# A change to a kernel

A Trainium2 kernel in raw Bass. Each change is traced through the code before it is run; then its result is given, and at the end why.

## The inputs

From the reference program:

~~~python
D_MODEL = 1024
BATCH = 1
SEQ = 2048
DEPTH = 1
MLA_HEADS = 4
QK_NOPE_DIM = 128
QK_ROPE_DIM = 64
QK_DIM = QK_NOPE_DIM + QK_ROPE_DIM
V_HEAD_DIM = 128
Q_LORA_RANK = 512
KV_LORA_RANK = 256
MLA_WIDTH = MLA_HEADS * V_HEAD_DIM
ROPE_THETA = 10000.0
Q_BLOCK = 128
POOL_WINDOWS = (2, 4, 8, 16)
POOL_GROUPS = len(POOL_WINDOWS)
POOL_WIDTH = D_MODEL - MLA_WIDTH
POOL_GROUP_DIM = POOL_WIDTH // POOL_GROUPS
MIX_WIDTH = MLA_WIDTH + POOL_WIDTH
IN_SPLITS = (Q_LORA_RANK, KV_LORA_RANK, QK_ROPE_DIM, MLA_WIDTH, POOL_WIDTH, POOL_WIDTH)
IN_WIDTH = sum(IN_SPLITS)
RMS_EPS = 1e-6
LN_EPS = 1e-5
N_META = 16
MIX_WIDTH_2 = D_MODEL
ATTN_WIDTH = MIX_WIDTH_2 // 2
HGRN_WIDTH = MIX_WIDTH_2 - ATTN_WIDTH
ATTN_HEADS = 8
ATTN_HEAD_DIM = ATTN_WIDTH // ATTN_HEADS
KV_RANK = 128
IDX_HEADS = 4
IDX_DIM = 64
TOPK_MAX = 256
HGRN_EXPAND = 128
HGRN_HEADS = HGRN_WIDTH // HGRN_EXPAND
HGRN_CHUNK = 64
REL_BUCKETS = 32
REL_MAX_DIST = 128
DN_ALPHA = (2 * DEPTH) ** 0.25
EPS = 1e-6
def setup_inputs(seed=0):
    out = dict(first_inputs(seed))
    for name, value in second_inputs(seed + 1).items():
        if name != "x":
            out[name + "_2"] = value
    return out
def setup_inputs(seed=0):
    import zlib
    import numpy as np
    out = dict(_drawn_inputs(seed))
    spreads = {}
    factors = {'q_norm_g': 8.0,
     'w_uq': 3.011,
     'kv_norm_g': 8.0,
     'pool_scale': 3.042,
     'ln_b': 2.718,
     'meta_tokens_2': 7.056,
     'rel_bias_2': 8.0,
     'kv_norm_g_2': 8.0,
     'hgrn_norm_g_2': 2.89,
     'ln_b_2': 2.676}
    for name, (base, spread) in spreads.items():
        noise = np.random.default_rng([zlib.crc32(name.encode()), seed]).standard_normal(out[name].shape)
        drawn = base * np.exp(spread * noise) if base else spread * noise
        out[name] = __import__('jax').numpy.asarray(drawn.astype(out[name].dtype))
    for name, factor in factors.items():
        out[name] = (out[name] * factor).astype(out[name].dtype)
    return out
~~~

## The kernel

This version passes the check below. Parts that the changes do not touch are left out, as marked.

~~~python
import concourse.bass as bass
import numpy as np
from concourse import mybir
from contextlib import ExitStack
D = 1024
S = 2048
P = 128
KC = D // P
TB = 512
G = S // TB
NB = S // P
BG = TB // P
H1 = 4
QR, KVR = 512, 256
ROPE = 64
QK_DIM = 192
RMS_EPS, LN_EPS = 1e-6, 1e-5
ALPHA = 2.0 ** 0.25
POOL_W = (2, 4, 8, 16)
HALO = 16
META = 16
H2, DH2 = 8, 64
HI = 4
TOPK = 256
H3 = 4
LEVELS = (64, 32, 16, 8, 4, 2, 1)
NEAR = 2 * P
# ... lines 28 to 30 left out
RING = 6
SLOTS = 4
# ... lines 33 to 53 left out
QUAD = 32
PARTS = P // QUAD
# ... lines 56 to 71 left out
    for st in mla_steps(g):
# ... lines 73 to 79 left out
def query_tiles(g):
# ... lines 81 to 90 left out
    yield from [("u", g, j) for j in range(4)]
    yield from [("q_nope", g, h) for h in range(H1)]
# ... lines 93 to 100 stand in the diff
META_TILES = ([("t5_row",), ("m_c",), ("m_c_sq",), ("m_v",), ("m_kh",), ("1mean", G - 1)] + [("m_f", h) for h in range(H3)] + [("1var", G - 1)]
# ... lines 102 to 140 left out
    st, after = plain[n], plain[n + 1]
# ... lines 142 to 149 left out
    for n, st in enumerate(plain):
# ... lines 151 to 167 left out
    kind, g = step[0], step[1]
# ... lines 169 to 180 left out
    if kind in ("2square", "2scale", "2store", "begun", "range", "bracket", "round", "ranked", "h_inverse"):
# ... lines 182 to 195 left out
def prob_tiles(i):
    return -(-(i + 1) // BG)
# ... lines 198 to 210 left out
PAIRS = H2 // 2
# ... lines 212 to 249 left out
    for st in attention_steps(g):
# ... lines 251 to 283 left out
        for step in second_steps(g):
# ... lines 285 to 287 left out
    return tiles
# ... lines 289 to 294 stand in the diff
        return ("w_in_kv", name[2])
    if kind == "krope":
        return ("w_in_kv", 2)
    if kind in ("xq", "gate_a", "u", "gate_b"):
# ... lines 299 to 308 stand in the diff
        return ("w_in2", SECOND_CHUNKS["c"])
    if kind == "m_f":
        return ("w_in2", SECOND_CHUNKS["f"] + name[1])
# ... lines 312 to 319 stand in the diff
            out.append((("w_uv",) + name[1:2], "w_uv", 0, name if name[0] == "m_v" else ("v2", name[1], BG - 1)))
# ... lines 321 to 325 left out
def program(nc, A, out_t):
    f32, bf16, i32 = mybir.dt.float32, mybir.dt.bfloat16, mybir.dt.int32
    ALU, ACT, AX = mybir.AluOpType, mybir.ActivationFunctionType, mybir.AxisListType
    u8, u16 = mybir.dt.uint8, mybir.dt.uint16
# ... lines 330 to 337 stand in the diff
            return ctx.enter_context(nc.semaphore(name))
        def alloc(stack, name, shape, dt=f32):
            return stack.enter_context(nc.sbuf_tensor(name, shape, dt))
        ring = [alloc(ctx, f"weights{i}", [P, KC * P]) for i in range(SLOTS)]
# ... lines 342 to 344 left out
        eps = alloc(ctx, "eps", [P, 2])
        even_odd = [alloc(ctx, f"group_{n}", [P, KC, TB]) for n in ("even", "odd")]
        y_all = alloc(ctx, "y_all", [P, KC, TB])
# ... lines 348 to 355 stand in the diff
        one = ExitStack()
# ... lines 357 to 359 left out
        q_nope = alloc(one, "q_nope", [P, H1, TB])
        q_rope = alloc(one, "q_rope", [P, H1, TB // 2])
        lat = alloc(one, "lat", [P, 4, TB])
        turns = alloc(one, "turns", [P, 2, TB])
# ... lines 364 to 371 left out
        mask = alloc(one, "mask", [P, 2, S], bf16)
# ... lines 373 to 385 left out
        bias = alloc(two, "bias", [P, H2, NEAR])
        state = alloc(two, "state", [P, H3, P])
        index = alloc(two, "index", [P, 2 * S])
        sel = alloc(two, "sel", [P, 2, S], bf16)
# ... lines 390 to 419 left out
        INDEX_END = 2 * S - 5 * P
        c_g = index[:, INDEX_END:INDEX_END + TB]
# ... lines 422 to 426 left out
        def probs_of(g, u, e):
            n = keys_of(BG * g + u // PAIRS)
            if g == 0:
                at = (u % 4) * 1024 + e * TB
                return index[:, at:at + n]
            if g == 1:
                y_flat = y_all[:, 0:4, :].rearrange("p k t -> p (k t)")
                of, at = ((index, S), (y_flat, 0) if u < PAIRS else (probs, S), (probs, 0))[u % 3]
# ... lines 435 to 442 left out
        def x_of(g):
# ... lines 444 to 449 stand in the diff
            return y_of(g)[:, 2:4, :]
        def near_of(g):
            return x_of(g)[:, 0:4, :].rearrange("p k t -> p (k t)").rearrange("p (h n) -> p h n", h=H2)
        def index_of(i):
            g, b = i // BG, i % BG
            n = keys_of(i)
            at = keys_of(i - 1) if b % 2 else 0
# ... lines 457 to 468 left out
        banks = [ctx.enter_context(nc.psum_tensor(f"bank{i}", [P, TB], f32)) for i in range(RING)]
        o_acc = [ctx.enter_context(nc.psum_tensor(f"o_acc{i}", [P, TB], f32)) for i in range(2)]
        tile_ready = sem("tile_ready")
        drained = [sem(f"drained{i}") for i in range(RING)]
        w_here = [sem(f"w_here{i}") for i in range(SLOTS)]
# ... lines 474 to 483 left out
        k_normed = sem("k_normed")
        q_normed = sem("q_normed")
# ... lines 486 to 494 left out
        y1_made = sem("y1_made")
        centred = sem("centred")
        squared = sem("squared")
        scaled = sem("scaled")
# ... lines 499 to 503 left out
        std_read = sem("std_read")
        c_normed = sem("c_normed")
# ... lines 506 to 513 left out
        h_free = sem("h_free")
# ... lines 515 to 527 left out
        row_max2 = sem("row_max2")
# ... lines 529 to 534 left out
        y2_made = sem("y2_made")
# ... lines 536 to 539 left out
        tail_centred = sem("tail_centred")
        tail_scaled = sem("tail_scaled")
        sum_step = sem("sum_step")
        ln_summed = sem("ln_summed")
# ... lines 544 to 549 stand in the diff
            def step(eng, ins):
                count[0] += 1
                ins.then_inc(semaphore, 1)
                eng.wait_ge(semaphore, count[0])
            return step
        def wait_x(eng, g, before):
            eng.wait_ge(x_here[g % 2], 32 * (before + 1 - (g % 2 == 0)))
# ... lines 557 to 568 stand in the diff
        def unit_no(g, u):
            return len(mla_units(0)) * g + u
        def by_quarter(ap):
# ... lines 572 to 603 stand in the diff
                wait_tile(eng, "2var", g - 1)
            else:
                wait_tile(eng, "1var", G - 1)
# ... lines 607 to 620 left out
        def _(sp):
# ... lines 622 to 630 left out
            sent = 0
            for name, arr, idx, _ in STREAM:
# ... lines 633 to 636 left out
                if name[0] == "xq" and name[2] == 0:
                    if name[1] == 0:
                        wait_tile(sp, "krope", G - 2)
                        load_x(0, A["x_t"])
                if name[0] == "1out" and name[2] == 0 and name[1] + 1 < G:
                    if name[1] == 0:
                        wait_tile(sp, "krope", G - 1)
# ... lines 644 to 651 stand in the diff
                    sp.wait_ge(stored, 16 * (G - 1))
                    load_x(0, x1_t)
                if name[0] == "2out" and name[2] == 0:
                    if name[1] + 1 < G:
                        if name[1] == 0:
                            sp.wait_ge(stored, 16 * G)
# ... lines 658 to 663 left out
                if name[0] == "f" and name[2] == 2 and name[1] + 1 < G:
                    of = slice(name[1] * TB, (name[1] + 1) * TB)
                    wait_drained(sp, "ki", name[1])
                    sp.dma_start(ki_rows[:, of], ki[:, of]).then_inc(ki_stored, 16)
                if name[0] == "2out" and name[2] == 4 and name[1] + 1 < G:
                    sp.wait_ge(ki_stored, 16 * (name[1] + 1))
                    sp.wait_ge(y2_made, BG * (name[1] + 1))
                    sp.dma_start(ki[:, 0:(name[1] + 1) * TB], ki_rows[:, 0:(name[1] + 1) * TB]).then_inc(ki_loaded, 16)
                if sent == SLOTS:
                    for dst, const in first_constants:
# ... lines 674 to 681 stand in the diff
                    sp.dma_start(vec[:], A["vec"]).then_inc(vec_here, 16)
            for c in range(KC):
                sp.wait_ge(x_out, 2 * G + c)
                sp.dma_start(out_t[:, c, (G - 1) * TB:], x_of(G - 1)[:, c, :]).then_inc(stored2, 16)
            sp.wait_ge(stored2, 16 * (G - 1 + KC))
        def wait_mid(eng, g, r, half):
# ... lines 688 to 700 left out
        def _(pool):
            step = counter(pool_step)
            sum_of = counter(sum_step)
# ... lines 704 to 712 stand in the diff
                ins.then_inc(ln_summed, 1)
# ... lines 714 to 736 left out
            def halve_half(g, r, half):
                bs = halves_of(g)[half]
                of = slice(bs[0], bs[-1] + 1)
                seen, part, taken, base = counts[:, of, r], brk[:, 2, of], brk[:, 3, of], brk[:, 4, of]
# ... lines 741 to 749 left out
                halve_of(pool, pool.tensor_tensor(taken, taken, steps_[:, of, r], ALU.mult))
                pool.tensor_tensor(mids[:, of, r + 1], taken, base, ALU.add).then_inc(half_mid_made[half], 1)
# ... lines 752 to 762 stand in the diff
                sum_query_squares(g)
                if g > 0:
                    sum_squares("1", g - 1, sq_view(probs))
                for j in range(4):
                    wait_drained(pool, "u", g, j)
                    step(pool, pool.tensor_copy(u_in[:, j, 0:HALO], halo[:, j, :]))
                    src = u_in[:, j, :]
                    for s in range(j + 1):
# ... lines 771 to 777 left out
                        src = dst
                    ins.then_inc(win_summed, 1)
# ... lines 780 to 785 stand in the diff
            sum_squares("1", G - 1, y_all)
            for g in range(G):
# ... lines 788 to 806 left out
                for b in range(BG):
# ... lines 808 to 811 left out
                    for h in range(H2):
                        if b > 0:
# ... lines 814 to 819 stand in the diff
            step = counter(act_step)
# ... lines 821 to 825 left out
            def latents(tag, g, features, sq, gain, before, at=0):
                for j in features:
# ... lines 828 to 836 left out
                    elif j == 0 and before is not None:
                        wait_tile(act, *before)
                    drains(A_(lat[:, at + j, :], bank(tag, g, j)[:], ACT.Copy, scale=vec[:, gain + j:gain + j + 1]), tag, g, j)
            def root(name, width, e, free=None):
# ... lines 841 to 847 stand in the diff
                def kv_latents(a, features):
                    latents("kv", a, features, prob_t, VEC["kv_g"], ("v", a - 2, BG - 1) if a > 1 else None, 2 * (a % 2))
                if g == 0:
# ... lines 851 to 857 stand in the diff
                    latents("xq", 0, range(1), y_of(0), VEC["q_g"], None)
# ... lines 859 to 865 left out
            def gain_and_store(tag, g, dst, signal):
                gain, shift = (VEC["ln_g"], VEC["ln_b"]) if tag == "1" else (VEC["ln_g2"], VEC["ln_b2"])
                act.wait_ge(scaled, g + 1 + (0 if tag == "1" else G))
                for c in range(KC):
                    ins = A_(x_of(g)[:, c, :], x_of(g)[:, c, :], ACT.Identity, scale=vec[:, gain + c:gain + c + 1],
                             bias=vec[:, shift + c:shift + c + 1])
# ... lines 872 to 876 left out
            for g in range(G):
# ... lines 878 to 884 left out
                for j in range(4):
                    wait_tile(act, "gate_a", g, j)
                    drains(A_(gate[:, j, :], bank("gate_a", g, j)[:], ACT.Silu), "gate_a", g, j)
                if g > 0:
                    gain_and_store("1", g - 1, x1_t, stored)
                for j in range(4):
                    wait_tile(act, "u", g, j)
                    drains(A_(u_in[:, j, HALO:], bank("u", g, j)[:], ACT.Copy), "u", g, j)
                for h in range(H1):
                    wait_tile(act, "q_nope", g, h)
                    drains(A_(q_nope[:, h, :], bank("q_nope", g, h)[:], ACT.Copy), "q_nope", g, h)
                for j in range(4):
                    wait_tile(act, "gate_b", g, j)
                    drains(A_(y_of(g)[:, 4 + j, :], bank("gate_b", g, j)[:], ACT.Silu), "gate_b", g, j)
# ... lines 899 to 942 left out
                    wait_tile(act, "index", i, c, h)
# ... lines 944 to 971 left out
            for g in range(G):
                he = he_of(g)
                for st in second_steps(g):
# ... lines 975 to 1017 left out
                    elif kind == "c":
                        wait_tile(act, *st)
                        step(act, A_(o_sb[:], bank(*st)[:], ACT.Square))
                        drains(A_(c_g, bank(*st)[:], ACT.Copy, scale=vec[:, VEC["kv_g2"]:VEC["kv_g2"] + 1]), *st)
# ... lines 1022 to 1028 stand in the diff
                    elif kind == "qa":
                        wait_tile(act, *st)
                        drains(A_(qa[:, st[2], :], bank(*st)[:], ACT.Copy, scale=DH2 ** -0.5), *st)
# ... lines 1032 to 1074 left out
                        wait_tile(act, "p2_t", i, 2 * p + e, c)
# ... lines 1076 to 1109 left out
        def _(dve):
# ... lines 1111 to 1156 left out
            def wide(ap, n):
                return ap.unsqueeze(1).broadcast_to([P, n, TB])
# ... lines 1159 to 1164 left out
                step(dve, V.tensor_reduce(same[:, c * QUAD:(c + 1) * QUAD], ident[:].rearrange("p (c n) -> p n c", n=QUAD), AX.X, ALU.add))
# ... lines 1166 to 1174 stand in the diff
                    wait_tile(dve, "k_nope", g, h)
# ... lines 1176 to 1180 left out
            def bias_of(n):
                scale = -QK_DIM ** -0.5
# ... lines 1183 to 1188 left out
                for c in range(PARTS):
                    at = 16 + PARTS * (n % 2)
                    V.tensor_tensor(stat[c * QUAD:(c + 1) * QUAD, at:at + PARTS], both[0:QUAD, :], third[0:QUAD, :],
                                    ALU.min).then_inc(row_max, 1)
            for g in range(G):
                rope_args(G + g, g)
                if g > 0:
# ... lines 1196 to 1203 stand in the diff
                    rotate("q_rope", g, pair)
# ... lines 1205 to 1213 left out
                for j, w in enumerate(POOL_W):
                    dve.wait_ge(win_summed, 4 * g + j + 1)
                    src, u = u_sum[:, j % 2, HALO:], u_in[:, j, HALO:]
# ... lines 1217 to 1220 left out
                for j in range(4):
                    wait_tile(dve, "mix", g, j)
                    wait_drained(dve, "gate_b", g, j)
                    ps = VEC["pool_scale"] + j
                    drains(V.scalar_tensor_tensor(out=y_of(g)[:, 4 + j, :], in0=bank("mix", g, j)[:], scalar=vec[:, ps:ps + 1],
                                                  in1=y_of(g)[:, 4 + j, :], op0=ALU.mult, op1=ALU.mult), "mix", g, j)
                units = mla_units(g)
                dve.wait_ge(pool_step, POOL_STEPS * (g + 1))
                if g == 0:
                    for r in range(PARTS):
                        mask_of(0, r)
                for st in mla_steps(g):
                    kind = st[0]
# ... lines 1234 to 1266 left out
                    elif kind == "blend":
                        i = st[1]
                        at = (i % BG) * P
                        wait_tile(dve, "share1_t", i)
                        share = o_sb[:].rearrange("p (h t) -> p h t", h=H1)
                        drains(V.tensor_tensor(share, bank("share1_t", i)[:].rearrange("p (h t) -> p h t", h=H1),
                                               gate[:, :, at:at + P], ALU.mult), "share1_t", i)
                        wait_drained(dve, "share1_t", i)
# ... lines 1275 to 1280 stand in the diff
            wait_tile(dve, "t5_row")
            step(dve, V.tensor_copy(stat[0:H2, 40:41], bank("t5_row")[0:H2, 0:1]))
            drains(V.tensor_scalar(t5_row, bank("t5_row")[0:H2, 0:3 * P], stat[0:H2, 40:41], None, ALU.subtract), "t5_row")
# ... lines 1284 to 1471 left out
            for g in range(G):
                he, ha, near = he_of(g), ha_of(g), near_of(g)
                for st in second_steps(g):
# ... lines 1475 to 1483 left out
                    elif kind == "begun":
# ... lines 1485 to 1489 left out
                            wait_drained(dve, "hq", g, 2 * pair + e)
# ... lines 1491 to 1499 stand in the diff
                            step(dve, V.tensor_copy(ki[e * DH2:(e + 1) * DH2, g * TB:(g + 1) * TB], bank(*st)[0:DH2, :]))
# ... lines 1501 to 1574 left out
                for st in attention_steps(g):
# ... lines 1576 to 1597 left out
                            wait_tile(dve, "p2_t", before, 2 * q + 1, prob_tiles(before) - 1)
# ... lines 1599 to 1603 left out
                            wait_tile(dve, "s2", i, h, c)
                            if c == len(chunks):
                                dve.wait_ge(near_made, H2 * i + h + 1)
                            drains(V.tensor_tensor_reduce(out=probs_of(g, u, e)[:, at:at + wide_], in0=bank("s2", i, h, c)[:, 0:wide_],
                                                          in1=add, scale=1.0, scalar=-HUGE, op0=ALU.add, op1=ALU.max,
                                                          accum_out=mx[:, h, 1 + c:2 + c]), "s2", i, h, c)
# ... lines 1610 to 1638 left out
                    elif kind == "blend":
# ... lines 1640 to 1644 left out
                        drains(V.tensor_tensor(share, bank("share_t", i)[:].rearrange("p (j t) -> p j t", j=PAIRS),
                                               gate[:, :, b * P:(b + 1) * P], ALU.mult), "share_t", i)
                        wait_drained(dve, "share_t", i)
# ... lines 1648 to 1667 stand in the diff
            done = [0]
# ... lines 1669 to 1693 stand in the diff
                    ins = M(bank(*name)[part, :], ring[n % SLOTS][:, k * P + part.start:k * P + part.stop], rhs[:, k, :],
                            start=(k < 2), stop=(k >= chunks - 2))
                ins.then_inc(tile_ready, 1)
# ... lines 1697 to 1744 left out
            for g in range(G):
# ... lines 1746 to 1780 left out
                for st in mla_steps(g):
# ... lines 1782 to 1815 left out
                    elif kind == "share":
# ... lines 1817 to 1819 left out
                        M(bank("share1_t", i)[:], ones[:], spread_1.rearrange("p n q -> p (n q)"), start=True, stop=True)\
# ... lines 1821 to 1834 stand in the diff
                claim(*name)
                for k in range(KC):
                    ins = M(bank(*name)[:, 0:META], w[:, k * P:(k + 1) * P], x_meta[:, k, :], start=(k == 0), stop=(k == KC - 1))
                ins.then_inc(tile_ready, 1)
# ... lines 1839 to 1892 left out
            for g in range(G):
# ... lines 1894 to 1999 left out
                for st in attention_steps(g):
# ... lines 2001 to 2038 left out
                            ins = nc.tensor.transpose(bank("p2_t", i, h, c)[:, (k % BG) * P:(k % BG + 1) * P],
                                                      probs_of(g, u, e)[:, k * P:(k + 1) * P], ident[:])
# ... lines 2041 to 2070 left out
                    elif kind == "shares":
                        i = st[1]
                        pe.wait_ge(shares_made, i + 1)
                        claim("share_t", i)
# ... lines 2075 to 2084 stand in the diff
def tiled(w, cols):
# ... lines 2086 to 2104 left out
    for pair in range(2):
# ... lines 2106 to 2134 left out
        "w_out2": np.stack([tiled(np.asarray(inp["w_out_2"])[0], c * P + ar(P)) for c in range(KC)]),
# ... lines 2136 to 2153 left out
        "w_out": np.stack([tiled(np.asarray(inp["w_out"]), c * P + ar(P)) for c in range(KC)]),
# ... lines 2155 to 2168 left out
~~~

## The check

Each version is built for the chip and then run in the instruction-level simulator with its race detector on. The run must end, and the outputs must be finite and agree with the reference within bounds. A version can fail by a data race, a semaphore race, a deadlock, NaN or inf, wrong values, a read of memory that it has not written, or a refusal by the build. The simulator fills memory that was never written with NaN and refuses most reads of bytes that still belong to an earlier tile. The race detector takes semaphore waits and drains, with what follows from them, as order. Queue order serves between TensorE's matmuls and transposes, except in the row-tile case below; on another engine it does not order a compute instruction's write after an earlier compute instruction's read, whatever the distance. It also counts as data races, when nothing orders them, two engines on one PSUM bank and 32-partition quadrant, reads included; two matmuls from different row tiles of one tiling mode into one bank and quadrant; and two Pool instructions in which different Q7 cores both read or both write the same 16 partitions, the cores being counted from each operand's start partition. A wait on an engine's compute instruction covers its earlier compute instructions. Most reads of SBUF or PSUM bytes last written under another tensor's name are refused, padding included.

## Change 1, to the kernel above

~~~diff
--- before.py
+++ after.py
@@ -93,8 +93,24 @@
     yield from [("q_rope", g, pair) for pair in range(2)]
     yield from [("gate_b", g, j) for j in range(4)]
     yield from [("mix", g, j) for j in range(4)]
+OPENED_BY = {1: 1, 2: 1, 5: 5, 3: 5, 6: 6, 7: 6, 4: 6}
+T_SUMS = {5: 0, 6: 1, 7: 2, 4: 3}
+HALF = TB // 2
+EARLY, LATE = slice(0, HALF), slice(HALF, TB)
+OUT_PAIRS = KC // 2
+def product_order(pairs):
+    out = [(0, 1)]
+    for n in range(pairs):
+        out += [(n, 6), (n, 5), (n, 7)]
+        out += [(n + 1, 1), (n, 4), (n, 2), (n, 3)] if n + 1 < pairs else [(n, 2), (n, 4), (n, 3)]
+    return out
+SUM_PAIRS = [(arr, 2 * n, 2 * n + 1) for arr in ("w_out", "w_out2") for n in range(OUT_PAIRS)]
+def weights_of_product(arr, n, m):
+    if m in T_SUMS:
+        return "sums", SUM_PAIRS.index((arr, 2 * n, 2 * n + 1)), T_SUMS[m]
+    return arr, 2 * n + (m == 3), 1 if m == 1 else 0
 def out_tiles(g, tag):
-    yield from [(tag + "out", g, c) for c in range(KC)]
+    yield from [(tag + "out", g, n, m) for n, m in product_order(OUT_PAIRS)]
     if g == G - 1 and tag == "2":
         yield (tag + "mean", g)
         yield (tag + "var", g)
@@ -289,6 +305,20 @@
 TILES = schedule()
 T = {name: n for n, name in enumerate(TILES)}
 assert len(T) == len(TILES)
+def is_product(name):
+    return name[0] in ("1out", "2out")
+def banks_of_tiles():
+    bank, turn, used, opened = {}, {}, [0] * RING, 0
+    for name in TILES:
+        if is_product(name) and OPENED_BY[name[-1]] != name[-1]:
+            bank[name] = bank[(*name[:-1], OPENED_BY[name[-1]])]
+        else:
+            bank[name] = opened % RING
+            opened += 1
+        turn[name] = used[bank[name]]
+        used[bank[name]] += 1
+    return bank, turn
+BANK, TURN = banks_of_tiles()
 def weight_of(name):
     kind = name[0]
     if kind == "kv":
@@ -299,10 +329,6 @@
         return ("w_in_q", 4 * ("xq", "gate_a", "u", "gate_b").index(kind) + name[2])
     if kind in ("q_nope", "q_rope"):
         return ("w_uq", 4 * (kind == "q_rope") + name[2])
-    if kind == "1out":
-        return ("w_out", name[2])
-    if kind == "2out":
-        return ("w_out2", name[2])
     if kind in SECOND_CHUNKS:
         return ("w_in2", SECOND_CHUNKS[kind] + (name[2] if len(name) > 2 else 0))
     if kind == "m_c":
@@ -312,8 +338,15 @@
     return None
 SECOND_CHUNKS = {"c": 0, "ki": 1, "qi": 2, "qa": 4, "gate2": 8, "hq": 12, "f": 16, "gate_h": 20}
 def stream_of(tiles):
-    out = []
+    out, products = [], []
     for name in tiles:
+        if is_product(name):
+            products.append((name, weights_of_product("w_out" if name[0] == "1out" else "w_out2", *name[2:])))
+            if len(products) == 2:
+                number = product_order(OUT_PAIRS).index(name[2:]) // 2
+                out.append(((*name[:2], number), None, [source for _, source in products], name))
+                products = []
+            continue
         if weight_of(name):
             out.append((name, *weight_of(name), name))
         if name[0] == "m_v" or (name[0] == "v2" and name[2] == 0):
@@ -330,8 +363,12 @@
     x1_t = nc.dram_tensor("x1_t", (P, KC, S), f32, kind="Internal").ap()
     ki_rows = nc.dram_tensor("ki_rows", (P, S), f32, kind="Internal").ap()
     t5_rows = nc.dram_tensor("t5_rows", (H2, 3 * P), f32, kind="Internal").ap()
+    w_sums = nc.dram_tensor("w_sums", (len(SUM_PAIRS), P, 4 * TB), f32, kind="Internal").ap()
     STREAM = stream_of(TILES)
     WSLOT = {name: n for n, (name, _, _, _) in enumerate(STREAM)}
+    W_COUNT = []
+    for n, (_, arr, _, _) in enumerate(STREAM):
+        W_COUNT.append((W_COUNT[n - SLOTS] if n >= SLOTS else 0) + (16 if arr else 32))
     ctx = ExitStack()
     with ctx:
         def sem(name):
@@ -348,8 +385,8 @@
         probs = alloc(ctx, "probs", [P, 2 * S])
         prob_t = alloc(ctx, "prob_t", [P, PT_SLOTS, TB])
         gate = alloc(ctx, "gate", [P, 4, TB])
-        std = alloc(ctx, "std", [P, TB])
-        rstd = alloc(ctx, "rstd", [P, TB])
+        roots = alloc(ctx, "roots", [P, 2, TB])
+        std, rstd = roots[:, 0, :], roots[:, 1, :]
         tmp = alloc(ctx, "tmp", [P, 2, TB])
         o_sb = alloc(ctx, "o_sb", [P, TB])
         stat = alloc(ctx, "stat", [P, 64])
@@ -444,6 +481,26 @@
             return even_odd[g % 2]
         def y_of(g):
             return y_all
+        def halves4(ap):
+            return ap.rearrange("p (k t) -> p k t", k=4)
+        staged_pair = [y_all[:, 4 * n:4 * n + 4, :].rearrange("p k t -> p (k t)") for n in range(2)]
+        pair_sums = [q_nope[:, :, :].rearrange("p h t -> p (h t)"), mask[:, :, :].bitcast(f32).rearrange("p a n -> p (a n)")]
+        def sums_of(tag, g):
+            s3 = halves4(roots[:, :, :].rearrange("p a t -> p (a t)"))
+            if tag == "1":
+                s1, s2 = tmp[:, :, :].rearrange("p a t -> p (a t)"), turns[:, :, :].rearrange("p a t -> p (a t)")
+                s4 = gate[:, 0:2, :].rearrange("p a t -> p (a t)")
+            elif g == 0:
+                s1, s2, s4 = probs[:, 0:1024], probs[:, 1024:2048], probs[:, 2048:3072]
+            elif g == 1:
+                s1, s2, s4 = index[:, 0:1024], index[:, 1024:2048], probs[:, 2048:3072]
+            else:
+                s1, s2, s4 = sel[:, 0, :].bitcast(f32), index[:, 0:1024], probs[:, 2048:3072]
+            return halves4(s1), halves4(s2), s3, halves4(s4)
+        def features_of_product(tag, g, m):
+            y = y_of(g)
+            s1, s2, s3, s4 = sums_of(tag, g)
+            return {1: y[:, 4:8, LATE], 2: y[:, 0:4, LATE], 3: s4, 4: y[:, 0:4, EARLY], 5: s1, 6: s2, 7: s3}[m]
         def he_of(g):
             return y_of(g)[:, 0:2, :], kh[:, g, 0:2, :]
         def ha_of(g):
@@ -544,6 +601,13 @@
         q_sq_made = sem("q_sq_made")
         q_summed = sem("q_summed")
         stored2 = sem("stored2")
+        pair_staged = sem("pair_staged")
+        pair_step = sem("pair_step")
+        pair_summed = sem("pair_summed")
+        pair_stored = sem("pair_stored")
+        y_summed = sem("y_summed")
+        y_summed_late = sem("y_summed_late")
+        res_step = sem("res_step")
         block = ctx.enter_context(nc.Block())
         def counter(semaphore):
             count = [0]
@@ -557,12 +621,14 @@
         def wait_tile(eng, *name):
             eng.wait_ge(tile_ready, T[name] + 1)
         def wait_drained(eng, *name):
-            n = T[name]
-            eng.wait_ge(drained[n % RING], n // RING + 1)
+            eng.wait_ge(drained[BANK[name]], TURN[name] + 1)
+        def wait_out(eng, tag, g, c):
+            for m in (7, 3) if c % 2 else (2, 4):
+                wait_drained(eng, tag + "out", g, c // 2, m)
         def bank(*name):
-            return banks[T[name] % RING]
+            return banks[BANK[name]]
         def drains(ins, *name):
-            ins.then_inc(drained[T[name] % RING], 1)
+            ins.then_inc(drained[BANK[name]], 1)
         def sq_view(buf):
             return buf[:].rearrange("p (k t) -> p k t", k=KC)
         POOL_STEPS = 4 + (0 + 1 + 2 + 3) + 4
@@ -572,32 +638,52 @@
             return ap.rearrange("p (k c n) -> p c k n", c=PARTS, n=QUAD)
         def residual(tag, g, dve, V):
             x_t = x_of(g)
-            for c in range(KC):
-                wait_tile(dve, tag + "out", g, c)
-                drains(V.scalar_tensor_tensor(out=x_t[:, c, :], in0=x_t[:, c, :], scalar=ALPHA,
-                                              in1=bank(tag + "out", g, c)[:], op0=ALU.mult, op1=ALU.add), tag + "out", g, c)
+            before = OUT_PAIRS * (g + (0 if tag == "1" else G))
+            for n, m in product_order(OUT_PAIRS):
+                name = (tag + "out", g, n, m)
+                wait_tile(dve, *name)
+                got, c, d = bank(*name)[:, 0:HALF], x_t[:, 2 * n, :], x_t[:, 2 * n + 1, :]
+                if m == 1:
+                    d2 = d.rearrange("p (a t) -> p a t", a=2)
+                    V.scalar_tensor_tensor(out=d2, in0=d2, scalar=ALPHA, in1=got.unsqueeze(1).broadcast_to([P, 2, HALF]),
+                                           op0=ALU.mult, op1=ALU.add).then_inc(res_step, 1)
+                    drains(V.scalar_tensor_tensor(out=c[:, EARLY], in0=c[:, EARLY], scalar=ALPHA, in1=got, op0=ALU.mult, op1=ALU.add), *name)
+                elif m == 2:
+                    drains(V.scalar_tensor_tensor(out=c[:, LATE], in0=c[:, LATE], scalar=ALPHA, in1=got, op0=ALU.mult, op1=ALU.add), *name)
+                else:
+                    if m in (6, 5):
+                        dve.wait_ge(res_step, before + n + 1)
+                    else:
+                        wait_drained(dve, *name[:-1], {4: 1, 7: 5, 3: 6}[m])
+                    to = d[:, LATE] if m in (6, 3) else d[:, EARLY] if m in (5, 7) else c[:, EARLY]
+                    drains(V.tensor_tensor(to, to, got, ALU.add), *name)
+        def late_sum(tag, g, dve, V):
+            _, s2, _, s4 = sums_of(tag, g)
+            dve.wait_ge(y_summed, 3 * (g + (0 if tag == "1" else G)) + 3)
+            dve.wait_ge(*((y1_made, BG * (g + 1)) if tag == "1" else (y2_made, BG * (g + 1))))
+            V.tensor_tensor(s4, y_of(g)[:, 0:4, LATE], s2, ALU.subtract).then_inc(y_summed_late, 1)
         def centre(tag, g, dve, V):
             x_t = x_of(g)
             wait_tile(dve, tag + "mean", g)
-            drains(V.tensor_scalar(rstd[:], bank(tag + "mean", g)[:], -1.0 / D, None, ALU.mult), tag + "mean", g)
+            drains(V.tensor_scalar(rstd, bank(tag + "mean", g)[:], -1.0 / D, None, ALU.mult), tag + "mean", g)
             wait_drained(dve, tag + "mean", g)
-            V.tensor_tensor(x_t[:], x_t[:], rstd[:].unsqueeze(1).broadcast_to([P, KC, TB]), ALU.add).then_inc(centred, 1)
+            V.tensor_tensor(x_t[:], x_t[:], rstd.unsqueeze(1).broadcast_to([P, KC, TB]), ALU.add).then_inc(centred, 1)
         def normalise(tag, g, dve, step, V):
             x_t = x_of(g)
             wait_drained(dve, tag + "var", g)
             dve.wait_ge(centred, g + 1 + (0 if tag == "1" else G))
             if tag == "1":
-                step(dve, V.reciprocal(rstd[:], std[:]))
+                step(dve, V.reciprocal(rstd, std))
             else:
-                V.reciprocal(rstd[:], std[:]).then_inc(std_read, 1)
+                V.reciprocal(rstd, std).then_inc(std_read, 1)
                 dve.wait_ge(std_read, N_STD[g] + 1)
-            V.tensor_tensor(x_t[:], x_t[:], rstd[:].unsqueeze(1).broadcast_to([P, KC, TB]), ALU.mult).then_inc(scaled, 1)
+            V.tensor_tensor(x_t[:], x_t[:], rstd.unsqueeze(1).broadcast_to([P, KC, TB]), ALU.mult).then_inc(scaled, 1)
         SECOND_CONSTANTS = ((rel, A["rel"]), (t5_hot, A["t5_hot"]), (anti, A["anti"]), (x_meta[:], A["meta_t"]),
                             (causal[:], A["causal"]), (mask_i, A["lev_mask"]), (halves[:], A["halves"]),
                             (v_meta[:], A["block_diag"]))
         N_CONST2 = 16 * len(SECOND_CONSTANTS)
         def second_begins(eng):
-            wait_tile(eng, "1out", G - 1, 0)
+            wait_tile(eng, "1out", G - 1, 0, 1)
             eng.wait_ge(const2_here, N_CONST2)
         def wait_y_free(eng, g):
             if g > 0:
@@ -644,8 +730,10 @@
                     else:
                         sp.wait_ge(stored, 16 * name[1])
                     load_x(name[1] + 1, A["x_t"])
+                if name == ("1out", 0, 0):
+                    sp.wait_ge(pair_stored, 16 * len(SUM_PAIRS))
                 if name == ("1out", G - 1, SLOTS):
-                    wait_tile(sp, "1out", G - 1, 0)
+                    wait_tile(sp, "1out", G - 1, 0, 1)
                     for dst, src in SECOND_CONSTANTS:
                         sp.dma_start(dst, src).then_inc(const2_here, 16)
                 if name == ("w_i", (), 0):
@@ -674,8 +762,13 @@
                         sp.dma_start(dst, const).then_inc(const_here, 16)
                 if sent >= SLOTS:
                     wait_tile(sp, *STREAM[sent - SLOTS][3])
-                src = A[arr][idx]
-                sp.dma_start(ring[sent % SLOTS][:, 0:src.shape[1]], src).then_inc(w_here[sent % SLOTS], 16)
+                if arr is None:
+                    for half, (of, n, part) in enumerate(idx):
+                        src = (w_sums if of == "sums" else A[of])[n][:, part * TB:(part + 1) * TB]
+                        sp.dma_start(ring[sent % SLOTS][:, half * TB:(half + 1) * TB], src).then_inc(w_here[sent % SLOTS], 16)
+                else:
+                    src = A[arr][idx]
+                    sp.dma_start(ring[sent % SLOTS][:, 0:src.shape[1]], src).then_inc(w_here[sent % SLOTS], 16)
                 sent += 1
                 if sent == 1:
                     load_x(0, A["x_t"], first=True)
@@ -704,9 +797,9 @@
             halve_of = counter(halve_step)
             def sum_features(tag, g):
                 total, x_t = probs[:, 0:TB], x_of(g)
-                wait_drained(pool, tag + "out", g, 0)
+                wait_out(pool, tag, g, 0)
                 for c in range(1, KC):
-                    wait_drained(pool, tag + "out", g, c)
+                    wait_out(pool, tag, g, c)
                     ins = pool.tensor_tensor(total, x_t[:, 0, :] if c == 1 else total, x_t[:, c, :], ALU.add)
                     if c < KC - 1:
                         sum_of(pool, ins)
@@ -752,11 +845,43 @@
                 pool.wait_ge(half_mid_made[half], pool_halvings(g, r + 1))
                 if r + 2 < ROUNDS:
                     halve_of(pool, pool.tensor_tensor(base, mids[:, of, r + 1], steps_[:, of, r + 2], ALU.subtract))
+            pair_of = counter(pair_step)
+            def sum_weights():
+                for n in range(len(SUM_PAIRS)):
+                    pool.wait_ge(pair_staged, 32 * (n + 1))
+                    if n >= 2:
+                        pool.wait_ge(pair_stored, 16 * (n - 1))
+                    c, d = staged_pair[n % 2][:, 0:2 * TB], staged_pair[n % 2][:, 2 * TB:4 * TB]
+                    c1, c2, d1, d2 = c[:, TB:2 * TB], c[:, 0:TB], d[:, TB:2 * TB], d[:, 0:TB]
+                    t1, t2, t3, t4 = (pair_sums[n % 2][:, k * TB:(k + 1) * TB] for k in range(4))
+                    pair_of(pool, pool.tensor_tensor(t1, d1, c1, ALU.subtract))
+                    pair_of(pool, pool.tensor_tensor(t2, d2, t1, ALU.subtract))
+                    pair_of(pool, pool.tensor_tensor(t3, d2, d1, ALU.subtract))
+                    pool.tensor_tensor(t4, c2, t2, ALU.subtract).then_inc(pair_summed, 1)
+            y_sum_of = counter(y_summed)
+            def sum_y(tag, g):
+                y = y_of(g)
+                s1, s2, s3, _ = sums_of(tag, g)
+                if tag == "1":
+                    for j in range(4):
+                        wait_drained(pool, "mix", g, j)
+                else:
+                    pool.wait_ge(h_free, H3 * (g + 1))
+                y_sum_of(pool, pool.tensor_tensor(s3, y[:, 4:8, LATE], y[:, 4:8, EARLY], ALU.subtract))
+                pool.wait_ge(y1_made if tag == "1" else y2_made, BG * g + 2)
+                if tag == "2" and g > 1:
+                    pool.wait_ge(row_max2, H2 * (BG * g + 3))
+                y_sum_of(pool, pool.tensor_tensor(s1, y[:, 4:8, EARLY], y[:, 0:4, EARLY], ALU.add))
+                if tag == "2" and g > 1:
+                    i = BG * g + BG - 1
+                    wait_tile(pool, "p2_t", i, H2 - 3, prob_tiles(i) - 1)
+                y_sum_of(pool, pool.tensor_tensor(s2, s1, y[:, 4:8, LATE], ALU.subtract))
             pool.memset(ones[:], 1.0).then_inc(const_made, 1)
             pool.memset(eps[:, 0:1], RMS_EPS).then_inc(const_made, 1)
             pool.memset(eps[:, 1:2], LN_EPS).then_inc(const_made, 1)
             pool.memset(halo[:], 0.0).then_inc(const_made, 1)
             pool.wait_ge(const_made, 4)
+            sum_weights()
             for g in range(G):
                 if g > 0:
                     sum_features("1", g - 1)
@@ -780,6 +905,7 @@
                 for j in range(4):
                     ins = pool.tensor_copy(halo[:, j, :], u_in[:, j, TB:TB + HALO])
                     step(pool, ins)
+                sum_y("1", g)
             pool.wait_ge(win_summed, 4 * G)
             sum_features("1", G - 1)
             second_begins(pool)
@@ -814,6 +940,7 @@
                             pool.wait_ge(row_max2, H2 * (i - 1) + h + 1)
                         pool.tensor_tensor(near[:, h, NEAR - wn:], bias[:, h, NEAR - wn:], sel[:, i % 2, n - wn:n],
                                            ALU.add).then_inc(near_made, 1)
+                sum_y("2", g)
             sum_features("2", G - 1)
         @block.scalar
         def _(act):
@@ -841,7 +968,16 @@
                 wait_tile(act, *name)
                 if free is not None:
                     act.wait_ge(*free)
-                drains(A_(std[:], bank(*name)[:], ACT.Sqrt, scale=1.0 / width, bias=eps[:, e:e + 1]), *name)
+                drains(A_(std, bank(*name)[:], ACT.Sqrt, scale=1.0 / width, bias=eps[:, e:e + 1]), *name)
+            def stage_pair(n):
+                arr, c, d = SUM_PAIRS[n]
+                for half, f in enumerate((c, d)):
+                    act.dma_start(staged_pair[n % 2][:, half * 2 * TB:(half + 1) * 2 * TB], A[arr][f]).then_inc(pair_staged, 16)
+            def store_pair(n):
+                act.wait_ge(pair_summed, n + 1)
+                act.dma_start(w_sums[n], pair_sums[n % 2]).then_inc(pair_stored, 16)
+                if n + 2 < len(SUM_PAIRS):
+                    stage_pair(n + 2)
             act.wait_ge(vec_here, 16)
             act.wait_ge(const_made, 4)
             for g in range(G):
@@ -851,7 +987,14 @@
                     kv_latents(0, range(1))
                 kv_latents(g, range(1, 2))
                 root(("kv_sq", g), KVR, 0, (k_normed, g) if g else None)
+                if g == 0:
+                    stage_pair(0)
+                    stage_pair(1)
                 rope_tables(g)
+                if g > 0:
+                    for n in range(4 * g - 4, 4 * g):
+                        if n < len(SUM_PAIRS):
+                            store_pair(n)
                 if g + 1 < G:
                     kv_latents(g + 1, range(1))
                 else:
@@ -1022,7 +1165,7 @@
                     elif kind == "c_sq":
                         wait_tile(act, *st)
                         act.wait_ge(std_read, C_STD[g])
-                        drains(A_(std[:], bank(*st)[:], ACT.Sqrt, scale=1.0 / P, bias=eps[:, 0:1]), *st)
+                        drains(A_(std, bank(*st)[:], ACT.Sqrt, scale=1.0 / P, bias=eps[:, 0:1]), *st)
                     elif kind == "v2":
                         wait_tile(act, *st)
                         drains(A_(v2[:, BG * g + st[2], :], bank(*st)[:], ACT.Copy), *st)
@@ -1166,9 +1309,9 @@
             for g in range(G):
                 rope_args(g, g)
                 wait_drained(dve, "kv_sq", g)
-                step(dve, V.reciprocal(rstd[:], std[:]))
+                step(dve, V.reciprocal(rstd, std))
                 kv_lat = lat[:, 2 * (g % 2):2 * (g % 2) + 2, :]
-                V.tensor_tensor(kv_lat, kv_lat, wide(rstd[:], 2), ALU.mult).then_inc(k_normed, 1)
+                V.tensor_tensor(kv_lat, kv_lat, wide(rstd, 2), ALU.mult).then_inc(k_normed, 1)
                 dve.wait_ge(rope_made, g + 1)
                 rotate_keys(g)
                 for h in range(H1):
@@ -1196,8 +1339,8 @@
                     centre("1", g - 1, dve, V)
                 dve.wait_ge(rope_made, G + g + 1)
                 wait_drained(dve, "q_sq", g)
-                step(dve, V.reciprocal(rstd[:], std[:]))
-                V.tensor_tensor(lat[:], lat[:], wide(rstd[:], 4), ALU.mult).then_inc(q_normed, 1)
+                step(dve, V.reciprocal(rstd, std))
+                V.tensor_tensor(lat[:], lat[:], wide(rstd, 4), ALU.mult).then_inc(q_normed, 1)
                 if g > 0:
                     normalise("1", g - 1, dve, step, V)
                 for pair in range(2):
@@ -1275,6 +1418,7 @@
                         dve.wait_ge(pv_done, H1 * (i + 1))
                         V.tensor_tensor(y_of(g)[:, 0:H1, at:at + P], o_acc[i % 2][:].rearrange("p (h t) -> p h t", h=H1), share,
                                         ALU.mult).then_inc(y1_made, 1)
+                late_sum("1", g, dve, V)
                 residual("1", g, dve, V)
             second_begins(dve)
             step(dve, V.tensor_copy(lev_mask[:].rearrange("p l t -> p (l t)"), mask_i))
@@ -1491,9 +1635,9 @@
                         decayed(g, pair, 0)
                     elif kind == "c_sq":
                         wait_drained(dve, *st)
-                        V.reciprocal(rstd[:], std[:]).then_inc(std_read, 1)
+                        V.reciprocal(rstd, std).then_inc(std_read, 1)
                         dve.wait_ge(std_read, C_STD[g] + 1)
-                        V.tensor_tensor(c_g, c_g, rstd[:], ALU.mult).then_inc(c_normed, 1)
+                        V.tensor_tensor(c_g, c_g, rstd, ALU.mult).then_inc(c_normed, 1)
                     elif kind == "ki":
                         wait_tile(dve, *st)
                         for e in range(2):
@@ -1648,20 +1792,21 @@
                         dve.wait_ge(pvm_done, i + 1)
                         V.tensor_tensor(y_of(g)[:, 0:4, b * P:(b + 1) * P], o_acc[i % 2][:].rearrange("p (j t) -> p j t", j=PAIRS),
                                         share, ALU.mult).then_inc(y2_made, 1)
+                late_sum("2", g, dve, V)
                 wait_x(dve, g, G + 2 * (g // 2) + 1)
                 residual("2", g, dve, V)
             x_t = x_of(G - 1)
             wait_tile(dve, "2mean", G - 1)
-            drains(V.tensor_scalar(rstd[:], bank("2mean", G - 1)[:], -1.0 / D, None, ALU.mult), "2mean", G - 1)
+            drains(V.tensor_scalar(rstd, bank("2mean", G - 1)[:], -1.0 / D, None, ALU.mult), "2mean", G - 1)
             wait_drained(dve, "2mean", G - 1)
             for c in range(KC):
-                V.tensor_tensor(x_t[:, c, :], x_t[:, c, :], rstd[:], ALU.add).then_inc(tail_centred, 1)
+                V.tensor_tensor(x_t[:, c, :], x_t[:, c, :], rstd, ALU.add).then_inc(tail_centred, 1)
             wait_drained(dve, "2var", G - 1)
             dve.wait_ge(tail_centred, KC)
-            V.reciprocal(rstd[:], std[:]).then_inc(std_read, 1)
+            V.reciprocal(rstd, std).then_inc(std_read, 1)
             dve.wait_ge(std_read, N_STD[G - 1] + 1)
             for c in range(KC):
-                V.tensor_tensor(x_t[:, c, :], x_t[:, c, :], rstd[:], ALU.mult).then_inc(tail_scaled, 1)
+                V.tensor_tensor(x_t[:, c, :], x_t[:, c, :], rstd, ALU.mult).then_inc(tail_scaled, 1)
         @block.tensor
         def _(pe):
             M = nc.tensor.matmul
@@ -1669,25 +1814,43 @@
             def claim(*name):
                 assert T[name] == done[0]
                 done[0] += 1
-                n = T[name]
-                if n >= RING:
-                    pe.wait_ge(drained[n % RING], n // RING)
-            def project(name, rhs, chunks, heads_made=None, parts=False):
+                if TURN[name] > 0:
+                    pe.wait_ge(drained[BANK[name]], TURN[name])
+            def project(name, rhs, chunks, parts=False):
                 n = WSLOT[name]
-                pe.wait_ge(w_here[n % SLOTS], 16 * (n // SLOTS + 1))
+                pe.wait_ge(w_here[n % SLOTS], W_COUNT[n])
                 claim(*name)
-                order = list(range(chunks)) if heads_made is None else [4, 5, 6, 7, 0, 1, 2, 3]
-                for at, k in enumerate(order):
+                for k in range(chunks):
                     if parts and k % 2 == 0:
                         pe.wait_ge(x_part[k // 2], 16)
-                    if heads_made is not None and k == 0:
-                        pe.wait_ge(y1_made, heads_made)
                     ins = M(bank(*name)[:], ring[n % SLOTS][:, k * P:(k + 1) * P], rhs[:, k, :],
-                            start=(at == 0), stop=(at == chunks - 1))
+                            start=(k == 0), stop=(k == chunks - 1))
                 ins.then_inc(tile_ready, 1)
+            def project_out(tag, g):
+                stage = g + (0 if tag == "1" else G)
+                made = y1_made if tag == "1" else y2_made
+                for at, (pair, m) in enumerate(product_order(OUT_PAIRS)):
+                    n = WSLOT[(tag + "out", g, at // 2)]
+                    if at % 2 == 0:
+                        pe.wait_ge(w_here[n % SLOTS], W_COUNT[n])
+                    if pair == 0 and m in (6, 5, 7):
+                        pe.wait_ge(y_summed, 3 * stage + {7: 1, 5: 2, 6: 3}[m])
+                    elif pair == 0 and m == 4:
+                        pe.wait_ge(made, BG * g + 2)
+                    elif pair == 0 and m == 2:
+                        pe.wait_ge(made, BG * (g + 1))
+                    elif pair == 0 and m == 3:
+                        pe.wait_ge(y_summed_late, stage + 1)
+                    name = (tag + "out", g, pair, m)
+                    claim(*name)
+                    of = features_of_product(tag, g, m)
+                    for k in range(4):
+                        ins = M(bank(*name)[:, 0:HALF], ring[n % SLOTS][:, at % 2 * TB + k * P:at % 2 * TB + (k + 1) * P], of[:, k, :],
+                                start=(OPENED_BY[m] == m and k == 0), stop=(k == 3), skip_group_check=True)
+                    ins.then_inc(tile_ready, 1)
             def project_halves(name, rhs, chunks):
                 n = WSLOT[name]
-                pe.wait_ge(w_here[n % SLOTS], 16 * (n // SLOTS + 1))
+                pe.wait_ge(w_here[n % SLOTS], W_COUNT[n])
                 claim(*name)
                 for k in range(chunks):
                     part = slice((k % 2) * ROPE, (k % 2 + 1) * ROPE)
@@ -1821,14 +1984,13 @@
                             .then_inc(tile_ready, 1)
                 for j in range(4):
                     wait_drained(pe, "mix", g, j)
-                for c in range(KC):
-                    project(("1out", g, c), y_of(g), KC, BG * (g + 1) if c == 0 else None)
+                project_out("1", g)
             second_begins(pe)
             claim("t5_row")
             M(bank("t5_row")[0:H2, 0:3 * P], rel, t5_hot, start=True, stop=True).then_inc(tile_ready, 1)
             def weights(key):
                 n = WSLOT[key]
-                pe.wait_ge(w_here[n % SLOTS], 16 * (n // SLOTS + 1))
+                pe.wait_ge(w_here[n % SLOTS], W_COUNT[n])
                 return ring[n % SLOTS]
             def meta_features(name):
                 w = weights(name)
@@ -2075,10 +2237,8 @@
                         for p in range(PAIRS):
                             ins = nc.tensor.transpose(bank("share_t", i)[:, p * P:(p + 1) * P], tmp[:, 0, p * P:(p + 1) * P], ident[:])
                         ins.then_inc(tile_ready, 1)
-                pe.wait_ge(y2_made, BG * (g + 1))
                 pe.wait_ge(h_free, H3 * (g + 1))
-                for c in range(KC):
-                    project(("2out", g, c), y_of(g), KC)
+                project_out("2", g)
             mean_of("2", G - 1)
             variance_of("2", G - 1, y_of(G - 1))
             assert done[0] == len(TILES)
~~~

### Trace

1. Hunks in order.
   - Schedule: each `out` stage becomes 28 products on half-width columns, ordered by `product_order(4)`.
   - `banks_of_tiles`: `BANK` and `TURN` replace `n % RING`. Products 2, 3, 4 and 7 reuse an open bank.
   - `stream_of`: two 512-column weight halves per slot. `W_COUNT` counts 16 or 32 per load.
   - DRAM `w_sums`; `std` and `rstd` become views of `roots`.
   - `staged_pair` lies in `y_all`, `pair_sums` in `q_nope` and `mask`. `sums_of` uses tmp, turns, roots, gate, probs, index and sel.
   - Semaphores: `pair_staged`, `pair_step`, `pair_summed`, `pair_stored`, `y_summed`, `y_summed_late`, `res_step`.
   - `residual`, `late_sum`, `wait_out` on the Vector side and its readers.
   - SP: a wait on `pair_stored`, and split loads.
   - Pool: `sum_weights`, `sum_y`. Act: `stage_pair`, `store_pair`.
   - PE: `project_out` replaces `project` for the outputs.

2. Does the algebra hold? Write A for `y[:, 0:4]`, B for `y[:, 4:8]`, E and L for the halves. Pool makes t1 = d1-c1, t2 = d2-d1+c1, t3 = d2-d1, t4 = c2-t2. The features are s1 = BE+AE, s2 = s1-BL, s3 = BL-BE, s4 = AL-s2.
   - c late gets p1+p2 = c1·BL + c2·AL.
   - c early gets p1 + (p6+p7+p4). p1+p6+p7 = (d2-d1)AE + c1(BE+AE), and p4 = (c2-d2+d1-c1)AE brings it to c1·BE + c2·AE.
   - d early gets p1+p5+(p6+p7) = d1·BE + d2·AE.
   - d late gets p1+p6+(p5+p3) = d1·BL + d2·AL.

   All four are right, and `T_SUMS` {5:0, 6:1, 7:2, 4:3} matches the stored order t1 to t4.

3. Are the banks safe? A pair opens three banks (products 1, 6, 5), so pair n+2 returns to pair n's banks. Product 1 of pair 2 comes after (1,7), hence after (0,4), (0,2), (0,3). `claim` waits `drained[BANK[name]]` at `TURN[name]`, so (0,7) starts only when DVE has read (0,6). `start` is true only for the opener at k = 0, so 7 and then 4 add onto p6. The Trainium skill's PSUM page allows a synchronised read in the middle of a group. Columns 0 to 255 are the same throughout. Closed by `pe.wait_ge(drained[BANK[name]], TURN[name])`.

4. Is `residual` ordered? Product 1 increments `res_step` on the d write; 6 and 5 wait `before + n + 1`. Product 7 waits 5's drain, 3 waits 6's, 4 waits 1's, and each writes the same half as the one it waits for. Product 2 touches c late, untouched before. `wait_out` asks 7 and 3 for d, 2 and 4 for c, the last writers of each half. Closed.

5. Weight slots: 28 products give 14 stream entries, each 2 x 512 columns in a 1024-column slot. `W_COUNT` adds 32 for such an entry, and the wait is for the whole sum in that slot. The slot is reloaded only after the entry's second product. This closes.

6. Staging, first trips. On Act at g = 0: `stage_pair(0)` then `stage_pair(1)`, with no wait between. Each issues two DMAs with `.then_inc(pair_staged, 16)`, so four transfers can be in flight on one semaphore, 64 in all. Pool's first trip is `pool.wait_ge(pair_staged, 32 * (n + 1))`, that is 32. Can another pair's increments meet it?
   The DMA page of the Trainium skill says completion is not FIFO per issuing engine, and that two DMAs in flight sharing one semaphore let a wait pass before the first has fully landed. Pair 1's 32 can therefore stand in for pair 0's. Nothing separates the four: `pair_staged` is new and has no other wait. This is a wait that different increments can meet, on the first trip of `sum_weights`.

7. Later trips of the staging. At g = 1 Act runs `store_pair(0)`, stages pair 2, then `store_pair(1)`, whose `pair_summed >= 2` Pool can meet without any store having landed. Both stores count on `pair_stored`. Pool at n = 2 waits `16 * (n - 1)` = 16, which store 1 can meet in place of store 0, although pair 2 overwrites `q_nope`, the source of store 0. The same fault appears again. At n = 6 the wait is for 80, and store 5 may already be in flight beside store 4.

8. Last trip: who waits for stores 6 and 7? Pool's greatest wait is 96. The only other wait is SP's `sp.wait_ge(pair_stored, 16 * len(SUM_PAIRS))` at ("1out", 0, 0), which is 128. Store 6 reads `q_nope`, store 7 reads `mask`. In the query stage at g = 0 Act writes `q_nope[:, h, :]` after `wait_tile(act, "q_nope", g, h)`, and DVE fills the mask with `mask_of(0, r)`. The weights for the q_nope tiles go out before ("1out", 0, 0) in the stream, so that SP wait does not precede these writes. Since `pair_stored` is new, no omitted untouched line can wait on it. Act having issued the DMA is not its completion. A data race between store 6 and Act's write is left open, and likewise store 7 and the mask.

9. `y_all` reuse: `stage_pair(n + 2)` follows `pair_summed >= n + 1`, whose increment sits on t4 and covers the earlier three. The first later Act write to `y_all` is in the last key trip, after `pair_summed >= 8`. This closes.

10. `sums_of("2", 0)` puts s1 in `probs[:, 0:1024]`. `sum_features` writes `probs[:, 0:TB]` once the first pair's outputs are drained, while product 5 of pairs 1 to 3 still reads s1. No wait in that function holds it back. Its call for g = 0 lies among lines 788 to 806, which are left out, so this is a suspicion only.

11. For tag 1, s4 goes into `gate[:, 0:2]` after `y1_made` reaches BG*(g+1), when all blends have read the gate; the next gate_a tile follows the products on PE. s3 in `roots` follows the mix drains, after q_sq has been consumed. Other readers of tmp and turns are partly left out.

12. Weighing. The arithmetic, the banks and the residual look right. The staging protocol is faulty: the shared `pair_staged` count of step 6 is met at the very start of Pool's work, `pair_stored` repeats it, and the unguarded reuse of `q_nope` and `mask` in step 8 comes later in the run. The first two are semaphore faults on every schedule, so a semaphore race is the forecast; a data race report is the nearest alternative.

Verdict before the run: it fails with a semaphore race (chance of passing: 4 in 100).

### Result

The version failed with a semaphore race.

~~~text
SemaphoreRace: Pool (I-955) waits for semaphore $189 pair_staged >= 32, which can be met by Activation (I-3405) (incremented it to 16), Activation (I-3406) (incremented it to 32) and also by Activation (I-3407) (incremented it to 48), Activation (I-3408) (incremented it to 64): on hardware the wait may pass after either.
~~~

## Trying a fix

Step 6 found it: Pool's `pair_staged >= 32` is pair 0's wait; I-3405 and I-3406 are its loads, I-3407 and I-3408 pair 1's. Each buffer needs its own count. Steps 7, 8 and 10 name the other unguarded reuses: `pair_stored`, `q_nope` with `mask`, likely `probs`.

~~~diff
--- before.py
+++ after.py
@@ -602,8 +602,8 @@
         q_summed = sem("q_summed")
         stored2 = sem("stored2")
-        pair_staged = sem("pair_staged")
+        pair_staged = [sem(f"pair_staged{i}") for i in range(2)]
         pair_step = sem("pair_step")
         pair_summed = sem("pair_summed")
-        pair_stored = sem("pair_stored")
+        pair_stored = [sem(f"pair_stored{i}") for i in range(2)]
         y_summed = sem("y_summed")
         y_summed_late = sem("y_summed_late")
@@ -732,5 +732,6 @@
                     load_x(name[1] + 1, A["x_t"])
                 if name == ("1out", 0, 0):
-                    sp.wait_ge(pair_stored, 16 * len(SUM_PAIRS))
+                    for stored_pair in pair_stored:
+                        sp.wait_ge(stored_pair, 16 * (len(SUM_PAIRS) // 2))
                 if name == ("1out", G - 1, SLOTS):
                     wait_tile(sp, "1out", G - 1, 0, 1)
@@ -798,4 +799,6 @@
             def sum_features(tag, g):
                 total, x_t = probs[:, 0:TB], x_of(g)
+                if tag == "2" and g == 0:
+                    wait_tile(pool, "2out", g, OUT_PAIRS - 1, 5)
                 wait_out(pool, tag, g, 0)
                 for c in range(1, KC):
@@ -849,7 +852,7 @@
             def sum_weights():
                 for n in range(len(SUM_PAIRS)):
-                    pool.wait_ge(pair_staged, 32 * (n + 1))
+                    pool.wait_ge(pair_staged[n % 2], 32 * (n // 2 + 1))
                     if n >= 2:
-                        pool.wait_ge(pair_stored, 16 * (n - 1))
+                        pool.wait_ge(pair_stored[n % 2], 16 * (n // 2))
                     c, d = staged_pair[n % 2][:, 0:2 * TB], staged_pair[n % 2][:, 2 * TB:4 * TB]
                     c1, c2, d1, d2 = c[:, TB:2 * TB], c[:, 0:TB], d[:, TB:2 * TB], d[:, 0:TB]
@@ -973,8 +976,8 @@
                 arr, c, d = SUM_PAIRS[n]
                 for half, f in enumerate((c, d)):
-                    act.dma_start(staged_pair[n % 2][:, half * 2 * TB:(half + 1) * 2 * TB], A[arr][f]).then_inc(pair_staged, 16)
+                    act.dma_start(staged_pair[n % 2][:, half * 2 * TB:(half + 1) * 2 * TB], A[arr][f]).then_inc(pair_staged[n % 2], 16)
             def store_pair(n):
                 act.wait_ge(pair_summed, n + 1)
-                act.dma_start(w_sums[n], pair_sums[n % 2]).then_inc(pair_stored, 16)
+                act.dma_start(w_sums[n], pair_sums[n % 2]).then_inc(pair_stored[n % 2], 16)
                 if n + 2 < len(SUM_PAIRS):
                     stage_pair(n + 2)
@@ -1035,4 +1038,6 @@
                     drains(A_(u_in[:, j, HALO:], bank("u", g, j)[:], ACT.Copy), "u", g, j)
                 for h in range(H1):
+                    if g == 0 and h == 0:
+                        act.wait_ge(pair_stored[0], 16 * (len(SUM_PAIRS) // 2))
                     wait_tile(act, "q_nope", g, h)
                     drains(A_(q_nope[:, h, :], bank("q_nope", g, h)[:], ACT.Copy), "q_nope", g, h)
@@ -1371,4 +1376,5 @@
                 dve.wait_ge(pool_step, POOL_STEPS * (g + 1))
                 if g == 0:
+                    dve.wait_ge(pair_stored[1], 16 * (len(SUM_PAIRS) // 2))
                     for r in range(PARTS):
                         mask_of(0, r)
~~~

Pair n + 2 is staged only after `pair_summed` has followed Pool's wait for pair n, so no later load can stand in, and each store count closes likewise. Final totals are 64 per buffer. The waits before `q_nope`, `mask` and `probs` are rewritten need only work already issued or independent of the waiter, so no deadlock is expected. Two more semaphores are used. The main risk is a hidden race over the borrowed `tmp`, `turns` or `index`. Chance of passing: 66 in 100.

The patched version passed the check.

The run confirms that the patched lines pass together; the patched version was not run on a chip. It cures the fault, with one count for each buffer. No run tested alone the split of `pair_stored` or the waits before `q_nope` and `mask_of(0, r)`. The wait before `probs` is reused guesses at left-out lines, and gives up the overlap of Pool's first sums of stage ("2", 0) with the products up to (3, 5).

## Why change 1 failed

The rule behind the message is on the Trainium skill's DMA page: completion is not FIFO per issuing engine, and two DMAs in flight sharing a semaphore can let a wait pass before the data it stands for has landed. Before the change these lines did not exist: output weights went straight into `ring`, one DMA for each load under its slot's `w_here`.

A chip could be harmed: the DMA page reports stale data measured on trn2 from this pattern, and here Pool would sum `y_all` bytes not yet landed. This kernel's chip run: not run.

The trace in hindsight. The forecast was right. Step 6 decided it, with the count of 32 against 64.

Step 12 says "The first two are semaphore faults on every schedule". The message confirms that for `pair_staged`. For `pair_stored`, step 7 derives it from the code, where nothing orders store 1's issue after store 0's landing or after Pool's wait for 16, and no run shows it. The patched version splits it all the same.

Step 8's doubt rests on the code, not on the message: no wait orders stores 6 and 7 before the writes of `q_nope` and the mask at g = 0. The patched version adds such waits, for 64 on `pair_stored[0]` before Act's `q_nope` writes and for 64 on `pair_stored[1]` before `mask_of(0, r)`. Step 10, resting on left-out lines, is answered by a wait for product (3, 5) before `probs[:, 0:TB]` is written. Neither has a failing run. Step 11 also leaned on left-out readers.

To carry over. When a change double-buffers DMA loads or stores, check for each wait that every increment it does not count is ordered after the wait, or after the increments that it does count. A semaphore for each buffer is one way to get this, where a buffer's next DMA is issued only after the wait for the one before. Check also that later writers of a borrowed buffer wait for the stores that read it.
